# Modulated transformer trunk: mixed attention, causal attention and two MLPs

A Trainium2 kernel in Tile, and a series of changes to it. Each change is traced through the code, then its result is given.

The kernel runs 256 tokens of width 1024 as two blocks of 128 partitions through two attention stages, each followed by an MLP of 16 hidden chunks. Most weights stream by DMA into four raw slots in the order of a plan, and `split` turns those for `mm3` into a high part (scalar engine) and a low part (vector engine, or GpSimd for the `w_out` pieces), so that `mm3` forms a product from three matmuls. Attention steps are generators that `together` and `pipe` interleave, with PSUM tiles in tags `a` to `d` of two slots each. Tile derives data dependencies and gives slots at first writes; `later` shifts priorities, and `behind` adds pure ordering edges between instructions.

## The inputs

The reference program's inputs, by name, type and shape:

~~~text
x: float32 [1, 256, 1024]
c: float32 [1, 1024]
positions: int32 [1, 256]
ab_w_in: float32 [1, 1024, 1224]
ab_q_norm: float32 [1, 256]
ab_w_uq: float32 [1, 256, 512]
ab_w_uiq: float32 [1, 256, 512]
ab_sinks: float32 [1, 8]
ab_w_out: float32 [1, 1024, 1024]
c_w_in: float32 [1, 1024, 3072]
c_w_out: float32 [1, 1024, 1024]
ada_w: float32 [2, 2, 1024, 3072]
ada_b: float32 [2, 2, 3072]
ln_g: float32 [2, 2, 1024]
ln_b: float32 [2, 2, 1024]
mlp_w1: float32 [2, 1024, 4096]
mlp_w2: float32 [2, 4096, 1024]
~~~

## The kernel

This version passes the check below. Parts that the changes do not touch are left out, as marked.

~~~python
import math
from contextlib import ExitStack, contextmanager
import numpy as np
import concourse.bass as bass
import concourse.mybir as mybir
import concourse.tile as tile
from concourse._compat import with_exitstack
from concourse.masks import make_identity
F32 = mybir.dt.float32
BF16 = mybir.dt.bfloat16
F32R = mybir.dt.float32r
I32 = mybir.dt.int32
AF = mybir.ActivationFunctionType
ALU = mybir.AluOpType
P = 128
D = 1024
KT = 8
NB = 2
HD = 64
ALPHA = 4 ** 0.25
LN_EPS = 1e-5
RMS_EPS = 1e-6
NEG = -1e38
SENT = -2e38
BIG = 3e38
NTOP = 64
IW_SCALE = 8 ** -0.5 * 64 ** -0.5
S_ADAB, S_LNG, S_LNB, S_QN, S_SINK, S_INV, S_C, S_END = 0, 96, 128, 160, 162, 170, 202, 210
NRAW = 4
NSPLIT = 6
SPLITS_LATER, ADA_LATER, ROWS_LATER = 200, 300, 0
LATER = {("ci", 0, 0): -1000, ("ci", 0, 1): -1000, ("w2", 0, 15, 0): -300, ("w2", 0, 15, 1): -300, ("co", 1, 1): -300, ("wo", 2, 0): 400, ("ada", 1, 6): 600, ("ada", 1, 7): 600, "cM1": 30, "cO011": -300, "cO100": 100, "wO000": 60, "wO100": 120, "wO101": 60, "wO110": -40, "wY10": -80}
BEHIND = {("w1", 0, 1, 0): "moments0", ("w1", 0, 1, 1): "norm0", ("w2", 0, 0, 0): "norm0",
          **{("ci", j, part): "norm" for j in (2, 3) for part in range(2)}}
X_STEPS = ({8: 4, 9: 4}, 13), ({i: 1 for i in range(3, 11)}, 12)
DIRECT = {("ada", 0, 8): "wh", ("ada", 0, 9): "wh", ("ada", 0, 10): "wl", ("ada", 0, 11): "wl", ("ada", 1, 0): "wh", ("ada", 1, 1): "wl"}
BESIDE = {"a0": [2, 2, 2, 2], "a1": [2, 2, 2, 2], "b0": [2, 2, 0, 0], "b1": [1, 1, 1, 1], "c10": [3, 1, 1, 1]}
def cw_parts(value, bits, count):
    parts, rest = [], value
    for _ in range(count):
        e = math.floor(math.log2(abs(rest)))
        q = 2.0 ** (e - bits + 1)
        c = math.floor(rest / q) * q
        parts.append(c)
        rest -= c
    return parts
@with_exitstack
def trunk(ctx: ExitStack, tc, c, x, pos, small, ln, ada, w_g, w_g1, w_uq, w_out, c_in, c_out, w1, w2, out):
    nc = tc.nc
    const = ctx.enter_context(tc.tile_pool(name="const", bufs=1))
    wp = ctx.enter_context(tc.tile_pool(name="wp", bufs=NRAW))
    sp = ctx.enter_context(tc.tile_pool(name="sp", bufs=NSPLIT))
    hp = ctx.enter_context(tc.tile_pool(name="hp", bufs=1))
    work = ctx.enter_context(tc.tile_pool(name="work", bufs=1))
    psum = ctx.enter_context(tc.tile_pool(name="psum", bufs=1, space=bass.MemoryType.PSUM))
    def pa(name):
        return psum.tile([P, 512], F32, name=name, tag="a", bufs=2)
    def pb(name):
        return psum.tile([P, 512], F32, name=name, tag="b", bufs=2)
    def pc(name):
        return psum.tile([P, 512], F32, name=name, tag="c", bufs=2)
    def pd(name):
        return psum.tile([P, 512], F32, name=name, tag="d", bufs=2)
    def col(shape, name, bufs=4, dtype=F32):
        return work.tile(shape, dtype, name=name, tag=name, bufs=bufs)
    def by_tensor(key):
        return key[0] == "ada" and (key[1] == 0 and key[2] >= 8 or key[1] == 1 and key[2] < 6)
    @contextmanager
    def later(n):
        if not n:
            yield
            return
        at = tc.cur_priority
        tc.cur_priority = at + n
        yield
        tc.cur_priority = at + (tc.cur_priority - at - n)
    def ada_ss(i):
        return [("ada", i, k) for k in range(8)]
    def ada_g(i):
        return [("ada", i, 8 + j) for j in range(4)]
# ... lines 81 to 84 left out
    ).split()]
    def mlp_plan(l, more, room):
        more, p = list(more), [("w1", l, 0)]
        for i in range(16):
# ... lines 89 to 104 left out
    def direct():
        return sum(key[0] in ("g", "g1") or key in DIRECT for key in plan[state["taken"]:state["next"] + 1])
    def fill():
        while state["next"] < len(plan) and state["next"] < state["taken"] + NRAW + direct():
            key = plan[state["next"]]
            src = source[key[0]](*key[1:])
            if key[0] in ("g", "g1"):
                cuts, tag = ((0, 712, 1424), "wl") if key[0] == "g" else ((0, 1024), "wh")
                parts[key] = []
                for lo, hi in zip(cuts, cuts[1:]):
                    t = sp.tile([P, 1024], F32, name="w_" + key[0], tag=tag)[:, :hi - lo]
# ... lines 116 to 121 left out
            if key in DIRECT:
                parts[key] = [sp.tile([P, 1024], F32, name="w_ada", tag=DIRECT[key]) for _ in range(2)]
# ... lines 124 to 127 left out
            t = wp.tile([P, 2048], F32, name="w_" + "_".join(map(str, key)), tag="w")
# ... lines 129 to 134 left out
            state["next"] += 1
    def split(dh, dl, src, eng=nc.vector):
        state["cast"] = nc.scalar.copy(dh, src)
        return eng.tensor_sub(dl, src, dh.bitcast(F32))
    def take():
# ... lines 140 to 156 left out
        else:
            cuts = (0, 1024, 2048)
            parts[key] = []
            for part, (lo, hi) in enumerate(zip(cuts, cuts[1:])):
                if key in (("w1", 0, 0), ("w1", 1, 0), ("w2", 0, 15)):
                    wh, wl = (work.tile([P, 1024], F32R, name=n, tag="q4", bufs=5) for n in ("wh", "wl"))
# ... lines 163 to 166 left out
                elif key == ("ci", 0):
                    if lo == 0:
                        wh, wl = (work.tile([P, 1040], F32R, name=n, tag="vv", bufs=2)[:, :1024] for n in ("wh", "wl"))
                    else:
                        wh = sp.tile([P, 1024], F32R, name="wh", tag="wh")
                        wl = work.tile([P, 6, 256], F32R, name="wl", tag="keys").rearrange("p a k -> p (a k)")[:, :1024]
                else:
                    wh = sp.tile([P, 1024], F32R, name="wh", tag="wh")[:, :hi - lo]
                    wl = sp.tile([P, 1024], F32R, name="wl", tag="wl")[:, :hi - lo]
# ... lines 176 to 187 left out
        fill()
    def beside(count=1):
        while count > 0 and state["taken"] < len(plan):
            key = plan[state["taken"]]
            if key[0] != "ada" and key not in [("wo", j) for j in range(4)]:
                break
            count -= (key[0] == "ada") * (1 + by_tensor(key))
            take()
    def need(key):
        while place[key] >= state["taken"]:
            take()
        if by_tensor(key):
            ada_columns()
            ada_end()
        return parts.get(key)
    def ahead(count):
        while count and state["taken"] < len(plan):
            if plan[state["taken"]][0] != "ada":
                count -= 1
            take()
    def mm3(ps, a, b, start, stop):
        return [nc.tensor.matmul(ps, a[0], b[0], start=start, stop=False),
                nc.tensor.matmul(ps, a[0], b[1], start=False, stop=False),
                nc.tensor.matmul(ps, a[1], b[0], start=False, stop=stop)]
    crow = work.tile([1, 1040], F32, name="crow", tag="vv", bufs=2)[:, :D]
    nc.sync.dma_start(crow, c)
    sm = const.tile([P, S_END], F32, name="sm")
    nc.sync.dma_start(sm, small)
    posi = const.tile([P, NB], I32, name="posi")
    nc.sync.dma_start(posi, pos)
    early = {}
    def load_early(k):
        for j in range(2):
            early[k, j] = work.tile([P, D], F32, name="early", tag="q4", bufs=5)
            nc.sync.dma_start(early[k, j], ada[0, k, :, j * D:(j + 1) * D])
    xt = []
    for b in range(NB):
        t = const.tile([P, D], F32, name=f"x{b}")
# ... lines 226 to 229 left out
    ones = work.tile([1, 1040], F32, name="ones", tag="vv", bufs=2)[:, :P]
    nc.gpsimd.memset(ones, 1.0)
    cB = const.tile([P, D], F32, name="cB")
# ... lines 233 to 236 left out
    cT = const.tile([P, KT], F32, name="cT")
    nc.scalar.activation(cT, sm[:, S_C:S_C + KT], AF.Silu)
    ident = const.tile([P, P], F32, name="ident")
    make_identity(nc, ident)
    four = const.tile([P, 1], F32, name="four")
    nc.vector.tensor_reduce(out=four, in_=ident[:, ::32], op=ALU.add, axis=mybir.AxisListType.X)
    identb = const.tile([P, P], BF16, name="identb")
    nc.gpsimd.tensor_copy(identb, ident)
    mA = const.tile([P, 256], F32, name="mA")
    mC = const.tile([P, 256], F32, name="mC")
# ... lines 247 to 254 left out
    sel = const.tile([24, KT, P], BF16, name="sel")
# ... lines 256 to 259 left out
    mhalf = const.tile([P, 1], F32, name="mhalf")
    nc.gpsimd.memset(mhalf, -0.5)
    def rsqrt(dst, src):
        state["pow"] = nc.gpsimd.tensor_tensor(out=dst, in0=src, in1=mhalf, op=ALU.pow)
    nsink = const.tile([P, 8], F32, name="nsink")
    nc.gpsimd.tensor_scalar(nsink, sm[:, S_SINK:S_SINK + 8], -1.0, None, op0=ALU.mult)
    mods = [const.tile([P, 24], F32, name=f"mod{i}") for i in range(4)]
    facA = [const.tile([P, KT], F32, name=f"facA{i}") for i in range(4)]
    facB = [const.tile([P, KT], F32, name=f"facB{i}") for i in range(4)]
    def ada_bias(key, j):
        _, i, o = key
        ch = o + 8 * j if o < 8 else 2 * o + j
        return mods[i][:, ch:ch + 1], sm[:, S_ADAB + 24 * i + ch:S_ADAB + 24 * i + ch + 1]
    def ada_product(key, j, w):
        junk = work.tile([P, D], BF16, name="junk", tag="junk", bufs=1)
# ... lines 275 to 283 left out
    def behind(what, m):
        if what in state:
            tc.add_manual_dep(m.ins, state[what].ins.name, mybir.DependencyInfo(
                mybir.DependencyClass.NoSync, mybir.DependencyReason.DATA))
    def in_turn(m):
        behind("turn", m)
        state["turn"] = m
# ... lines 291 to 298 left out
    def ada_copy():
        ada_end()
        if state["rows"] is None:
            return
        (key, ps), state["rows"] = state["rows"], None
        rows = work.tile([P, 512], F32, name="adarows", tag="r2", bufs=8)[:, :256]
        behind("exp", nc.scalar.copy(rows, ps[:, :256]))
        state["copied"] = key, ps, rows
    def ada_columns():
        ada_end()
        ada_copy()
        if state["copied"] is None:
            return
        (key, ps, rows), state["copied"] = state["copied"], None
        for j in range(2):
            in_turn(nc.tensor.matmul(ps[:, 256 + j:257 + j], rows[:, j * P:(j + 1) * P], four, start=True, stop=True))
        state["columns"] = key, ps
    def ada_end():
        if state["columns"] is None:
            return
        (key, ps), state["columns"] = state["columns"], None
        _, i, o = key
        a, z, step = (o, o + 9, 8) if o < 8 else (2 * o, 2 * o + 2, 1)
        behind("least", nc.vector.tensor_add(mods[i][:, a:z:step], ps[:, 256:258],
                                             sm[:, S_ADAB + 24 * i + a:S_ADAB + 24 * i + z:step]))
        ada_factors(key)
    done = set()
    def ada_factors(key):
        _, i, o = key
        done.add((i, o))
        if i and o < 8 and all((i, k) in done for k in range(8)) or i == 0 and o < 8:
            a, z = (o, o + 1) if i == 0 else (0, 8)
            m = mods[i]
            if i == 0:
                nc.vector.tensor_scalar_add(facA[0][:, a:z], m[:, 8 + a:8 + z], 1.0)
            else:
                g = sm[:, S_LNG + 8 * (i - 1) + a:S_LNG + 8 * (i - 1) + z]
                bb = sm[:, S_LNB + 8 * (i - 1) + a:S_LNB + 8 * (i - 1) + z]
                nc.vector.scalar_tensor_tensor(facA[i][:, a:z], in0=m[:, 8 + a:8 + z], scalar=1.0, in1=g,
                                               op0=ALU.add, op1=ALU.mult)
                nc.vector.scalar_tensor_tensor(facB[i][:, a:z], in0=m[:, 8 + a:8 + z], scalar=1.0, in1=bb,
                                               op0=ALU.add, op1=ALU.mult)
                nc.vector.tensor_add(facB[i][:, a:z], facB[i][:, a:z], m[:, a:z])
    def row_bcast(cols, name):
        pt = col([P, 3, KT], "bc3", 2, BF16)
        rest = col([P, KT], "bcrest", 2)
        nc.gpsimd.tensor_copy(pt[:, 0], cols)
        nc.gpsimd.tensor_sub(rest, cols, pt[:, 0])
        nc.gpsimd.tensor_copy(pt[:, 1], rest)
# ... lines 348 to 351 left out
        rows = work.tile([24, P], BF16, name="bcrows", tag="bcrows", bufs=2)
        nc.scalar.copy(rows, ps[:24, :P])
        r = const.tile([P, D], F32, name=name, tag=name, bufs=1)
# ... lines 355 to 360 left out
    def gate_row(i):
        need(("ada", i, 11))
        gc = col([P, KT], "gcol", 2)
        nc.vector.tensor_scalar_add(gc, mods[i][:, 16:24], 1.0)
        return row_bcast(gc, "gateB")
    def ln_rows(i):
        t = [const.tile([P, D], F32, name=n, tag=n, bufs=1) for n in ("lngB", "lnbB")]
        for j in range(2):
            nc.sync.dma_start(t[j], ln[j, i:i + 1].to_broadcast([P, D]))
        return t
    def new_hT():
        return [hp.tile([P, KT, 256], F32R, name=n, tag=n) for n in ("hTh", "hTl")]
    def modulate(src, b, i, hT):
        for h in range(2):
            ps = pc("ps_mod")
            for j in range(4):
                k = 4 * h + j
                nc.tensor.transpose(ps[:, j * P:(j + 1) * P], src[:, k * P:(k + 1) * P], ident)
            t = work.tile([P, 4, P], F32, name="h32", tag="r2", bufs=8)
            for j in range(4):
                k = 4 * h + j
                if (h == 0 or b == 0) and not (i == 2 and b == h == 0 and j > 1):
                    nc.scalar.activation(t[:, j], ps[:, j * P:(j + 1) * P], AF.Identity,
                                         bias=facB[i][:, k:k + 1], scale=facA[i][:, k:k + 1])
                else:
                    nc.vector.tensor_scalar(t[:, j], ps[:, j * P:(j + 1) * P], facA[i][:, k:k + 1],
                                            facB[i][:, k:k + 1], op0=ALU.mult, op1=ALU.add)
            split(hT[0][:, 4 * h:4 * h + 4, b * P:(b + 1) * P], hT[1][:, 4 * h:4 * h + 4, b * P:(b + 1) * P], t)
    def project(ps, hT, b, pieces, n=512):
        per = KT // 4
        for k in range(KT):
            wh, wl = need(pieces[k // 4])[k // per % 2]
            s = slice((k % per) * n, (k % per + 1) * n)
            q = slice(b * P, (b + 1) * P)
            mm3(ps[:, :n], (hT[0][:, k, q], hT[1][:, k, q]), (wh[:, s], wl[:, s]), k == 0, k == KT - 1)
    def rope(src, heads, b, dsts, eng=nc.vector):
        t1 = work.tile([P, 8, HD], F32, name="rope1", tag="r2", bufs=8)[:, :heads]
        t2 = work.tile([P, 8, HD], F32, name="rope2", tag="r2", bufs=8)[:, :heads]
        cs = cosT[:, b:b + 1, :].to_broadcast([P, heads, HD])
        lo = sinT[:, b:b + 1, :32].to_broadcast([P, heads, 32])
        hi = sinT[:, b:b + 1, 32:].to_broadcast([P, heads, 32])
        eng.tensor_mul(t1, src, cs)
        eng.tensor_mul(t2[:, :, :32], src[:, :, 32:], lo)
        eng.tensor_mul(t2[:, :, 32:], src[:, :, :32], hi)
        for d, view in dsts:
            state["vector"] = eng.tensor_add(d, view(t1), view(t2))
    plain = lambda t: t
    def evac(ps, n=512):
        t = work.tile([P, 512], F32, name="evac", tag="r2", bufs=8)
        nc.scalar.copy(t[:, :n], ps[:, :n])
        return t
    def heads_of(t):
        return t.rearrange("p (h d) -> p h d", d=HD)
    def to_T(srcs, dst):
        ps = pc("ps_T")
        for j, s in enumerate(srcs):
            nc.tensor.transpose(ps[:, j * P:(j + 1) * P], s, ident)
        for d, rows in dst:
            nc.scalar.copy(d[rows], ps[rows, :len(srcs) * P].rearrange("p (n q) -> p n q", q=P))
    def attend(b, qT, kT, vv, mask, y, apart, sinks, side=""):
        nk = P * (b + 1)
        negm = col([P, 8], "negm")
        room = iter(BESIDE.get(side, [3] * 4 if apart else [0] * 4))
        head = lambda p, half: half * 4 + p if apart else 2 * p + half
        heads = "p (h q) -> p h q" if apart else "p (q h) -> p h q"
        for p0 in (0, 2):
            pv = pd("ps_pv")
            for half in range(2):
                ada_copy()
                pipe.append(half_step(b, p0, half, qT, kT, vv, mask, y, heads, head, sinks, negm, pv))
                advance()
                count = next(room)
                beside(count) if count else ada_columns()
                yield
    pipe = []
    def advance():
        for s in pipe[::-1]:
            if next(s, pipe) is pipe:
                pipe.remove(s)
    def drain():
        while pipe:
            advance()
    def half_step(b, p0, half, qT, kT, vv, mask, y, heads, head, sinks, negm, pv):
        nk = P * (b + 1)
        ps = pb("ps_s")
        pr = work.tile([P, 2, 256], F32, name="prob", tag="prob", bufs=3)
        for j in range(2):
            in_turn(nc.tensor.matmul(ps[:, j * 256:j * 256 + nk], qT[:, p0 + j, b * P:(b + 1) * P],
                                     kT(p0 + j, half)[:, :nk], start=True, stop=True))
        for j in range(2):
            hd = head(p0 + j, half)
            state["least"] = nc.vector.tensor_tensor_reduce(
                out=pr[:, j, :nk], in0=ps[:, j * 256:j * 256 + nk], in1=mask, scale=-(HD ** -0.5),
                scalar=(nsink[:, hd:hd + 1] if sinks else BIG), op0=ALU.add, op1=ALU.min,
                accum_out=negm[:, hd:hd + 1])
            state["exp"] = nc.scalar.activation(pr[:, j, :nk], pr[:, j, :nk], AF.Exp, bias=negm[:, hd:hd + 1], scale=-1.0)
        yield
        pt = pc("ps_pt")
        for j in range(2):
            for kb in range(b + 1):
                o = (j * (b + 1) + kb) * P
                in_turn(nc.tensor.transpose(pt[:, o:o + P], pr[:, j, kb * P:(kb + 1) * P], ident))
        flat = work.tile([P, 512], F32, name="probT", tag="probT", bufs=2)[:, :2 * nk]
        nc.scalar.copy(flat, pt[:, :2 * nk])
        yield
        for j in range(2):
            for kb in range(b + 1):
                o = (j * (b + 1) + kb) * P
                i = 2 * half + j
                in_turn(nc.tensor.matmul(pv[:, i * 65:(i + 1) * 65], flat[:, o:o + P], vv(kb, head(p0 + j, half)),
                                         start=(kb == 0), stop=(kb == b)))
        yield
        if half == 0:
            return
        pv = pv[:, :260].rearrange("p (h j e) -> p h j e", h=2, j=2)
        den = col([P, 2, 2, 1], "den")
        if sinks:
            ex = col([P, 2, 2], "sinkexp")
            nc.vector.tensor_sub(ex, *(t.rearrange(heads, h=2)[:, :, p0:p0 + 2] for t in (negm, nsink)))
            nc.scalar.activation(ex, ex, AF.Exp)
            nc.vector.tensor_tensor(out=den[:, :, :, 0], in0=pv[:, :, :, 64], in1=ex, op=ALU.add)
            nc.vector.reciprocal(den, den)
        else:
            nc.vector.reciprocal(den, pv[:, :, :, 64:65])
        yv = y.rearrange(heads.replace("q)", "q d)").replace("h)", "h d)") + " d", h=2, d=HD)[:, :, p0:p0 + 2, :]
        nc.vector.tensor_mul(yv, pv[:, :, :, :64], den.to_broadcast([P, 2, 2, HD]))
    def together(*gens):
        gens = list(gens)
        while gens:
            for g in list(gens):
                if next(g, gens) is gens:
                    gens.remove(g)
    def y_half(y, yT, h):
        ps = pc("ps_yT")
        for j in range(4):
            nc.tensor.transpose(ps[:, j * P:(j + 1) * P], y[:, (4 * h + j) * P:(4 * h + j + 1) * P], ident)
        t = evac(ps)
        split(yT[0][:, 4 * h:4 * h + 4], yT[1][:, 4 * h:4 * h + 4], t.rearrange("p (n q) -> p n q", q=P))
    def new_yT(b):
        hi = work.tile([P, KT, P], F32R, name="yTh", tag="q4", bufs=5)
        if b == 0:
            return hi, work.tile([P, KT, P], F32R, name="yTl", tag="q4", bufs=5)
        lo = work.tile([P, 1040], F32R, name="yTl", tag="vv", bufs=2)[:, :D]
        return hi, lo.rearrange("p (n q) -> p n q", n=KT)
    def out_part(ps, yT, key, kq, start, stop):
        halves = need(key)
        for k in range(4):
            wh, wl = halves[k // 2]
            s = slice((k % 2) * 512, (k % 2 + 1) * 512)
            kt = 4 * kq + k
            mm3(ps, (yT[0][:, kt], yT[1][:, kt]), (wh[:, s], wl[:, s]), start and k == 0, stop and k == 3)
    def new_z():
        return work.tile([P, D], F32, name="z", tag="w4", bufs=2), col([P, 2, 6], "stats")
    def residual(b, h, ps, gB, zst):
        z, st = zst
        s = slice(h * 512, (h + 1) * 512)
        m = nc.vector.tensor_mul(z[:, s], ps, gB[:, s])
        nc.vector.scalar_tensor_tensor(z[:, s], in0=xt[b][:, s], scalar=ALPHA, in1=z[:, s], op0=ALU.mult, op1=ALU.add)
        return m, nc.vector.bn_stats(st[:, h], z[:, s])
    def moments(st):
        mv = col([P, 2], "mv")
        nc.vector.bn_aggr(mv, st.rearrange("p a s -> p (a s)"))
        rs = col([P, 1], "rs")
        state["moments"] = nc.vector.tensor_scalar_add(rs, mv[:, 1:2], LN_EPS)
        rsqrt(rs, rs)
        return mv, rs
    def norm(b, zst):
        z, st = zst
        mv, rs = moments(st)
        state["moments%d" % b] = state["moments"]
        for h in range(2):
            s = slice(h * 512, (h + 1) * 512)
            m = nc.vector.tensor_scalar(z[:, s], z[:, s], mv[:, 0:1], rs, op0=ALU.subtract, op1=ALU.mult)
            state["norm"] = state["norm%d" % b] = m
    def new_x(zs, gb):
        for b in range(NB):
            for h in range(2):
                s = slice(h * 512, (h + 1) * 512)
                behind("vector", nc.vector.tensor_mul(xt[b][:, s], zs[b][0][:, s], gb[0][:, s]))
                yield
                behind("vector", nc.vector.tensor_add(xt[b][:, s], xt[b][:, s], gb[1][:, s]))
                yield
    def renew(finish, gb, i):
        need(("ada", i, 7))
        zs = [new_z() for b in range(NB)]
        hT = new_hT()
        for b in range(NB):
            finish(b, zs[b])
            norm(b, zs[b])
            if b == 0:
                behind("moments", firsts[-1][1])
            ahead(1)
            modulate(zs[b][0], b, i, hT)
        return hT, new_x(zs, gb)
    xT = [work.tile([P, 4, 256], F32, name=f"xT{h}", tag="w4", bufs=2) for h in range(2)]
    for h in range(2):
        for b in range(NB):
            to_T([xt[b][:, (4 * h + j) * P:(4 * h + j + 1) * P] for j in range(4)], [(xT[h][:, :, b * P:(b + 1) * P], slice(0, P))])
    g0, g2 = ([f(n) for b in range(NB)] for f, n in ((pb, "ps_g0"), (pd, "ps_g2")))
    g1 = [pa("ps_g1") for b in range(NB)]
    def group(ps, b, k, hk, s):
        w = need(("g", k // 2))[k % 2]
        nc.tensor.matmul(ps[b][:, :s.stop - s.start], hk[:, b * P:(b + 1) * P], w[:, s], start=k == 0, stop=k == KT - 1)
    for k in range(KT):
        if k < 2:
            for j in range(2):
                ada_product(("ada", 0, k), j, early[k, j])
        else:
            need(("ada", 0, k))
        if k == 0:
            h32 = hp.tile([P, KT, 256], F32, name="h32", tag="hTh")
# ... lines 572 to 583 left out
    posf = const.tile([P, NB], F32, name="posf")
    m = nc.vector.tensor_copy(posf, posi)
    tc.add_manual_dep(m.ins, state[("ada", 0, 1), 1].ins.name, mybir.DependencyInfo(
        mybir.DependencyClass.NoSync, mybir.DependencyReason.DATA))
    ang = const.tile([P, NB, 32], F32, name="ang")
    for b in range(NB):
        nc.vector.tensor_scalar_mul(ang[:, b], sm[:, S_INV:S_INV + 32], posf[:, b:b + 1])
    kk = const.tile([P, NB, 32], F32, name="kk")
# ... lines 592 to 598 left out
    cosT = const.tile([P, NB, HD], F32, name="cosT")
    sinT = const.tile([P, NB, HD], F32, name="sinT")
# ... lines 601 to 607 left out
    warm = const.tile([P, 1], F32, name="warm")
    nc.scalar.activation(warm, cosT[:, 0, :1], AF.Exp)
    acc, g0 = g0, work.tile([P, 1040], F32, name="g0", tag="vv", bufs=2)
# ... lines 611 to 615 left out
    pair = work.tile([P, 4, 256], F32, name="pair", tag="pair")
    mB, cqT = pair[:, :2], pair[:, 2:]
    keys = work.tile([P, 6, 256], F32, name="keys", tag="keys")
# ... lines 619 to 622 left out
    iw = work.tile([P, NB, 8], F32, name="iw")
    vB = work.tile([P, NB, 65], F32, name="vB")
    vA = work.tile([P, NB, 2, 65], F32, name="vA")
    nc.gpsimd.memset(vB[:, :, 64:], 1.0)
    nc.gpsimd.memset(vA[:, :, :, 64:], 1.0)
    for b in range(NB):
        t = g0[b]
        sq = work.tile([P, D], BF16, name="junk", tag="junk", bufs=1)
# ... lines 631 to 635 left out
        cqn = work.tile([P, 256], F32, name="cqn", tag="prob2", bufs=2)
# ... lines 637 to 643 left out
    for b in range(NB):
        t = g0[b]
        q = slice(b * P, (b + 1) * P)
        kd = work.tile([P, 4, 2, HD], F32, name="kd", tag="r2", bufs=8)[:, :2]
# ... lines 648 to 660 left out
    def q4(name):
        return work.tile([P, 4, 256], F32, name=name, tag="q4", bufs=5)
    def to_qT(qf, dst, b):
        n = P // len(dst)
        to_T([qf[:, j * P:(j + 1) * P] for j in range(4)],
             [(d[:, :, b * P:(b + 1) * P], slice(i * n, (i + 1) * n)) for i, d in enumerate(dst)])
    iqT, aqT = q4("iqT"), q4("aqT")
    bqT = work.tile([P, 1040], F32, name="bqT", tag="vv", bufs=2)[:, :1024].rearrange("p (n q) -> p n q", n=4)
# ... lines 669 to 676 left out
    def b_rope(ps, dst, b):
        qr = work.tile([P, 8, HD], F32, name="qr", tag="r2", bufs=8)
        rope(heads_of(ps), 8, b, [(qr, plain)])
        to_qT(qr.rearrange("p h d -> p (h d)"), dst, b)
    def a_rope(ps, b):
        qr = work.tile([P, 4, 2, HD], F32, name="qr", tag="r2", bufs=8)
        rope(heads_of(ps), 8, b, [(qr.rearrange("p q h d -> p h q d"), hf)])
        to_qT(qr.rearrange("p q h d -> p (q h d)"), [aqT], b)
    def a_krope(t, b):
        kr = work.tile([P, 8, HD], F32, name="kr", tag="r2", bufs=8)
        rope(heads_of(t[:, :P]), 2, b, [(kr[:, :2], plain)])
        nc.vector.tensor_copy(vA[:, b, :, :64], heads_of(t[:, P:256]))
        ps = pc("ps_T")
        nc.tensor.transpose(ps[:, :P], kr[:, :2].rearrange("p h d -> p (h d)"), ident)
        for half in range(2):
            rows = slice(half * HD, (half + 1) * HD)
            nc.scalar.copy(akT[half][rows, b * P:(b + 1) * P], ps[rows, :P])
    def index(b):
        nk = P * (b + 1)
        m = mC[:, P:] if b == 0 else mC
        sc = work.tile([P, 256], F32, name="score", tag="prob2", bufs=2)
        first = True
        for p0 in (0, 2):
            for half in range(2):
                ps = pb("ps_i")
                rl = work.tile([P, 2, 256], F32, name="rl", tag="prob", bufs=3)
# ... lines 703 to 706 left out
                for j in range(2):
                    hd = 2 * (p0 + j) + half
                    nc.vector.scalar_tensor_tensor(sc[:, :nk], in0=rl[:, j, :nk], scalar=iw[:, b, hd:hd + 1],
                                                   in1=(m if first else sc[:, :nk]), op0=ALU.mult, op1=ALU.add)
                    first = False
        return sc
    def select(b, sc):
        nk = P * (b + 1)
        m = mC[:, P:] if b == 0 else mC
        for r in range(NTOP // 8):
            mx = col([P, 8], "mx")
            nc.vector.max(out=mx, in_=sc[:, :nk])
            nc.vector.match_replace(out=sc[:, :nk], in_to_replace=mx, in_values=sc[:, :nk], imm_value=SENT)
            if r % 2 and r < NTOP // 8 - 1:
                yield
        nc.vector.scalar_tensor_tensor(mB[:, b, :nk], in0=m, scalar=SENT, in1=sc[:, :nk], op0=ALU.add, op1=ALU.subtract)
    ys = [work.tile([P, D], F32, name=f"y{b}", tag="w4", bufs=2) for b in range(NB)]
    def a_prep(b):
        a_krope(ak[b], b)
        a_rope(aq[b], b)
    def a_side(b):
        yield from attend(b, aqT, lambda p, half: akT[half], lambda kb, hd: vA[:, kb, hd // 4], mA[:, P:] if b == 0 else mA,
                          ys[b][:, :512], True, True, "a%d" % b)
    def b_side(b):
        yield from attend(b, bqT, lambda p, half: bkT[half], lambda kb, hd: vB[:, kb], mB[:, b, :P * (b + 1)], ys[b][:, 512:],
                          False, False, "b%d" % b)
    scores = [None, None]
    def index_keys(b):
        scores[b] = index(b)
    def steps(*todo):
        for f, *args in todo:
            with later(LATER.get(names[f] + str(args[0]), 0)):
                f(*args)
            yield
    def iq(b):
        b_rope(b_queries(1, b), [iqT], b)
    def bq(b):
        b_rope(b_queries(0, b), [bqT], b)
# ... lines 745 to 751 left out
    def pick(b):
        if b not in picks:
            picks[b] = select(b, scores[b])
        next(picks[b], None)
# ... lines 756 to 762 left out
    def mixed_out(ys, name, i, first, second, under_first, under_second, after):
        yT, accs, zs, got = [None, None], {}, {}, {}
        got["ln"] = ln_rows(i)
        def step(s):
            op, *n = s
            b = int(n[0]) if n else 0
            if op in todo:
                with later(LATER.get(s, 0)):
                    todo[op](b)
            if op == "Y":
                if n[1] == "0":
                    yT[b] = new_yT(b)
                with later(LATER.get(name[0] + s, 0)):
                    y_half(ys[b], yT[b], int(n[1]))
                if n[1] == "1":
                    zs[b] = new_z()
            elif op == "O":
                h, kq = int(n[1]), int(n[2])
                if (b, h) not in accs:
                    accs[b, h] = pa("ps_out")
                need((name, 2 * h + kq))
                with later(LATER.get(name[0] + s, 0)):
                    out_part(accs[b, h], yT[b], (name, 2 * h + kq), kq, kq == 0, kq == 1)
            elif op == "G":
                with later(LATER.get(name[0] + s, 0)):
                    got["gate"] = gate_row(i)
            elif op == "R":
                with later(LATER.get(name[0] + s, 0)):
                    residual(b, int(n[1]), accs[b, int(n[1])], got["gate"], zs[b])
            elif op == "N":
                with later(LATER.get(name[0] + s, 0)):
                    norm(b, zs[b])
            elif op == "M":
                if b == 0:
                    need(("ada", i + 1, 7))
                    got["h"] = new_hT()
                with later(LATER.get(name[0] + s, -100)):
                    modulate(zs[b][0], b, i + 1, got["h"])
        def go(todo):
            for group in todo.split("|"):
                for s in group.split():
                    step(s)
                yield
        together(first, go(under_first))
        together(second, go(under_second))
        while lates:
            behind("least", lates.pop())
        drain()
        together(go(after))
        def rest():
            step("M1")
            return new_x([zs[0], zs[1]], got["ln"])
        return got["h"], rest
    hT, rest = mixed_out(ys, "wo", 0, side(st[4]), side(st[5]),
                         "s1 Y00 | s1 | s1 O000 Y10 | O100",
                         "G | | Y01 O001 R00",
                         "O010 O011 R01 N0 Y11 | M0 O101 | O110 R10 | O111 R11 | N1")
    def mlp(l, hT, rest, rows):
        held = l == 0
        steps, at = X_STEPS[l]
        acc = [[(pd if b else pa)("ps_m2") for h in range(2)] for b in range(NB)]
        us = {}
        def first(i):
            halves = need(("w1", l, i))
            ps = pb("ps_m1")
            for f in range(2):
                for k in range(KT):
                    wh, wl = halves[k // 4]
                    s = slice((k % 4) * 256 + f * P, (k % 4) * 256 + (f + 1) * P)
                    mm3(ps[:, f * 256:(f + 1) * 256], (wh[:, s], wl[:, s]), (hT[0][:, k], hT[1][:, k]), k == 0, k == KT - 1)
            r = work.tile([P, 512], F32, name="relu", tag="r2", bufs=8)
            uh = work.tile([P, 512], F32R, name="uh", tag="r2", bufs=8)
            ul = work.tile([P, 512], F32R, name="ul", tag="r2", bufs=8)
# ... lines 836 to 841 left out
        def first_tokens(i, b):
# ... lines 843 to 849 left out
            r = work.tile([P, 512], F32, name="relu", tag="r2", bufs=8)
            if b == 0:
                us[i] = [work.tile([P, 512], F32R, name=n, tag="r2", bufs=8) for n in ("uh", "ul")]
# ... lines 853 to 857 left out
            split(*(u.rearrange("p (f t) -> p f t", f=2)[:, :, q] for u in us[i]),
                  r[:, 256:].rearrange("p (f t) -> p f t", f=2))
        def second(i, b, h):
            halves = need(("w2", l, i))
            for f in range(2):
                s = slice(f * 256 + b * P, f * 256 + (b + 1) * P)
                wh, wl = halves[f]
                o = slice(h * 512, (h + 1) * 512)
                for m in mm3(acc[b][h], (us[i][0][:, s], us[i][1][:, s]), (wh[:, o], wl[:, o]),
                             i == 0 and f == 0, i == 15 and f == 1):
                    if i > 13 or b and i == 13:
                        behind("last", m)
                        state["last"] = m
# ... lines 871 to 876 left out
        for i in range(16):
            if i >= 1:
                need(("w2", l, i - 1))
            if held and i == 15:
                need(("w2", l, i))
                ahead(2)
            if i > 1:
                first(i)
            if held and i == 15:
                for cast, low in firsts:
                    behind("cast", cast)
                    behind("vector", low)
            if i == at:
                gB, gb = rows()
            for _ in range(steps.get(i, 0)):
                next(more)
            if i < 15:
                need(("w1", l, i + 1))
            if 1 <= i < 15:
                for b in range(NB):
                    for h in range(2):
                        if not (b and i == 14):
                            second(i - 1, b, h)
        need(("w2", l, 15))
        def finish(b, zst):
            for i in range(14 - b, 15) if held or not b else ():
                for h in range(2):
                    second(i, b, h)
            for h in range(2):
                for i in range(13, 16) if b and not held else (15,):
                    second(i, b, h)
                m, done = residual(b, h, acc[b][h], gB, zst)
                behind("norm" if held and b else None if held else "done", m)
                state["done"] = done
        return finish, gb
    finish, gb = mlp(0, hT, rest, lambda: (gate_row(1), ln_rows(1)))
    hT, more = renew(finish, gb, 2)
    ys = [work.tile([P, D], F32, name=f"y{b}", tag="w4", bufs=2) for b in range(NB)]
    def c_project(g, got):
        qT = q4("cqT_")
        kT = [q4("ckT_"), work.tile([P, 4 + 2 * g, 256], F32, name="ckT_", tag=("pair", "keys")[g])[:, :4]]
        for half in range(2):
            nc.gpsimd.memset(kT[half][(1 - half) * HD:(2 - half) * HD], 0.0)
        vv = work.tile([P, 1040], F32, name="vv", tag="vv", bufs=2)
        vv = vv.rearrange("p (b h e) -> p b h e", b=NB, h=8)
        got += [qT, kT, vv]
        nc.gpsimd.memset(vv[:, :, :, 64:], 1.0)
        def products(part, b):
            ps = (pd if g == 0 and b else pa)("ps_c")
            project(ps, hT, b, [("ci", 6 * g + 2 * part), ("ci", 6 * g + 2 * part + 1)])
            if part == 2:
                nc.scalar.copy(vv[:, b, :, :64], heads_of(ps))
            else:
                b_rope(ps, ([qT], kT)[part], b)
        for part, b in ([(0, 0), (1, 0), (0, 1), (1, 1)] if g == 0 else [(0, 0), (0, 1), (1, 0), (1, 1)]) + [(2, 0), (2, 1)]:
            products(part, b)
            if b == 1:
                ahead(1)
            if g == 0 and (part, b) != (0, 0):
                for _ in range(2):
                    next(more, None)
            yield
    def c_attend(g, got, blocks=range(NB)):
        qT, kT, vv = got
        for b in blocks:
            yield from attend(b, qT, lambda p, half: kT[half][:, p], lambda kb, hd: vv[:, kb, hd], mC[:, P:] if b == 0 else mC,
                              ys[b][:, g * 512:(g + 1) * 512], False, False, "c%d%d" % (g, b))
    got = [[], []]
    together(c_project(0, got[0]))
    together(c_attend(0, got[0]), c_project(1, got[1]))
    hT, rest = mixed_out(ys, "co", 2, c_attend(1, got[1], [0]), c_attend(1, got[1], [1]),
                         "| | Y00 | | O000 | | Y10",
                         "G | O100 | Y01 O001 R00 | O010 | O011 R01 | N0",
                         "Y11 O101 O110 R10 O111 R11 N1 M0")
    finish, gb = mlp(1, hT, rest, lambda: (gate_row(3), ln_rows(3)))
    zs = [new_z() for b in range(NB)]
    for b in range(NB):
        finish(b, zs[b])
        z = zs[b][0]
        mv, rs = moments(zs[b][1])
        for s in (slice(0, 512), slice(512, D)):
            nc.vector.scalar_tensor_tensor(z[:, s], in0=z[:, s], scalar=mv[:, 0:1], in1=gb[0][:, s],
                                           op0=ALU.subtract, op1=ALU.mult)
        cuts = (0, 512, 768, D) if b else (0, 512, D)
        for q, lo, hi in zip((nc.sync, nc.scalar, nc.sync), cuts, cuts[1:]):
            nc.vector.scalar_tensor_tensor(xt[b][:, lo:hi], in0=z[:, lo:hi], scalar=rs, in1=gb[1][:, lo:hi],
                                           op0=ALU.mult, op1=ALU.add)
            q.dma_start(out[b * P:(b + 1) * P, lo:hi], xt[b][:, lo:hi])
def _ktiles(w, cols):
    k = w.shape[0] // P
    return w[:, cols].reshape(k, P, -1).transpose(1, 0, 2).reshape(P, -1)
def _layout(a):
# ... lines 969 to 973 left out
    small = [lane(a["ada_b"].reshape(-1)), lane(a["ln_g"].reshape(-1)), lane(a["ln_b"].reshape(-1)),
             lane(a["ab_q_norm"][0]), np.broadcast_to(a["ab_sinks"], (P, 8)),
             np.broadcast_to((10000.0 ** (-np.arange(0, HD, 2, dtype=np.float32) / np.float32(HD))).astype(np.float32)[None], (P, 32)),
             lane(a["c"].reshape(-1))]
    arrs["ln"] = np.stack([a["ln_g"].reshape(4, D), a["ln_b"].reshape(4, D)])
    arrs["small"] = np.concatenate(small, axis=1)
    aw = a["ada_w"].reshape(4, D, 3 * D).transpose(0, 2, 1)
    pairs = [c for k in range(8) for c in (k, 8 + k)] + list(range(16, 24))
    arrs["ada"] = aw.reshape(4, 24, P, D)[:, pairs].reshape(4, 12, 2, P, D).transpose(0, 1, 3, 2, 4).reshape(4, 12, P, 2 * D)
    for i, o in [(0, o) for o in range(8, 12)] + [(1, o) for o in range(6)]:
        m = a["ada_w"].reshape(4, D, 24, P)[i][:, pairs[2 * o:2 * o + 2]].reshape(D, 2 * P)
        arrs["ada"][i, o] = _ktiles(m, slice(None))
    w = a["ab_w_in"][0]
    halves = lambda m: np.stack([m[:, :m.shape[1] // 2], m[:, m.shape[1] // 2:]])
    arrs["w_g"] = np.concatenate([w[:, 768:], w[:, 512:768]], axis=1).reshape(4, 2, P, 712).transpose(0, 2, 1, 3).reshape(4, P, -1)
    arrs["w_g1"] = _ktiles(w, slice(0, 512)).reshape(P, 4, 1024).transpose(1, 0, 2)
    arrs["w_uq"] = _ktiles(np.concatenate([a["ab_w_uq"][0], a["ab_w_uiq"][0]], axis=1), slice(None))
    proj = lambda m, n: np.concatenate([halves(_ktiles(m, slice(s, s + 512))) for s in n])
    arrs["w_out"] = proj(a["ab_w_out"][0], (0, 512))
    arrs["c_in"] = proj(a["c_w_in"][0], (0, 1024, 2048, 512, 1536, 2560))
    arrs["c_out"] = proj(a["c_w_out"][0], (0, 512))
    arrs["w1"] = np.stack([np.stack([_ktiles(m, slice(256 * i, 256 * i + 256)) for i in range(16)]) for m in a["mlp_w1"]])
    arrs["w2"] = a["mlp_w2"].reshape(2, 16, 2, P, D).transpose(0, 1, 3, 2, 4).reshape(2, 16, P, 2 * D)
    return {k: np.ascontiguousarray(v) for k, v in arrs.items()}
def kernel(**inputs):
# ... lines 999 to 1002 left out
    args = {k: nc.dram_tensor(f"in_{k}_dram", v.shape, mybir.dt.from_np(v.dtype), kind="ExternalInput").ap()
            for k, v in arrs.items()}
    o = nc.dram_tensor("out_0_dram", (NB * P, D), F32, kind="ExternalOutput").ap()
# ... lines 1006 to 1010 left out
~~~

## The check

Each version is built for the chip and then run in the instruction-level simulator with its race detector on. The run must end, and the outputs must be finite and agree with the reference within bounds. A version can fail by a data race (a PSUM bank conflict among them), a semaphore race, a deadlock, NaN or inf, wrong values, a read of memory that it has not written, or a refusal by the build. The simulator fills memory that was never written with NaN and refuses most reads of bytes that still belong to an earlier tile. Tile gives a tile its slot at its first write; tiles of one tag take their slots in the order in which the code first writes them, while other ready work may be reordered; a deadlock over slots is found when the kernel is built.

## Change 1, to the kernel above

~~~diff
--- before.py
+++ after.py
@@ -1,5 +1,6 @@
 import math
 from contextlib import ExitStack, contextmanager
+from itertools import islice
 import numpy as np
 import concourse.bass as bass
 import concourse.mybir as mybir
@@ -29,7 +30,7 @@
 NRAW = 4
 NSPLIT = 6
 SPLITS_LATER, ADA_LATER, ROWS_LATER = 200, 300, 0
-LATER = {("ci", 0, 0): -1000, ("ci", 0, 1): -1000, ("w2", 0, 15, 0): -300, ("w2", 0, 15, 1): -300, ("co", 1, 1): -300, ("wo", 2, 0): 400, ("ada", 1, 6): 600, ("ada", 1, 7): 600, "cM1": 30, "cO011": -300, "cO100": 100, "wO000": 60, "wO100": 120, "wO101": 60, "wO110": -40, "wY10": -80}
+LATER = {("ci", 0, 0): -1000, ("ci", 0, 1): -1000, ("w2", 0, 15, 0): -300, ("w2", 0, 15, 1): -300, ("co", 1, 1): -300, ("wo", 2, 0): 400, ("ada", 1, 6): 600, ("ada", 1, 7): 600, "cM1": 30, "cV": 40, "cO011": -300, "cO100": 100, "wO000": 60, "wO100": 120, "wO101": 60, "wO110": -40, "wY10": -80}
 BEHIND = {("w1", 0, 1, 0): "moments0", ("w1", 0, 1, 1): "norm0", ("w2", 0, 0, 0): "norm0",
           **{("ci", j, part): "norm" for j in (2, 3) for part in range(2)}}
 X_STEPS = ({8: 4, 9: 4}, 13), ({i: 1 for i in range(3, 11)}, 12)
@@ -379,13 +380,14 @@
             t = work.tile([P, 4, P], F32, name="h32", tag="r2", bufs=8)
             for j in range(4):
                 k = 4 * h + j
-                if (h == 0 or b == 0) and not (i == 2 and b == h == 0 and j > 1):
+                if j < 2 if i == 2 and b == 0 else h == 0 or b == 0:
                     nc.scalar.activation(t[:, j], ps[:, j * P:(j + 1) * P], AF.Identity,
                                          bias=facB[i][:, k:k + 1], scale=facA[i][:, k:k + 1])
                 else:
                     nc.vector.tensor_scalar(t[:, j], ps[:, j * P:(j + 1) * P], facA[i][:, k:k + 1],
                                             facB[i][:, k:k + 1], op0=ALU.mult, op1=ALU.add)
-            split(hT[0][:, 4 * h:4 * h + 4, b * P:(b + 1) * P], hT[1][:, 4 * h:4 * h + 4, b * P:(b + 1) * P], t)
+            state["split"] = split(hT[0][:, 4 * h:4 * h + 4, b * P:(b + 1) * P],
+                                   hT[1][:, 4 * h:4 * h + 4, b * P:(b + 1) * P], t)
     def project(ps, hT, b, pieces, n=512):
         per = KT // 4
         for k in range(KT):
@@ -548,9 +550,15 @@
             finish(b, zs[b])
             norm(b, zs[b])
             if b == 0:
-                behind("moments", firsts[-1][1])
+                behind("norm", firsts[1][1])
             ahead(1)
+            m = state["cast"]
             modulate(zs[b][0], b, i, hT)
+            if b == 0:
+                behind("cast", m)
+                for _, low in firsts[2:]:
+                    behind("split", low)
+                state["firsts"] = firsts[-1][1]
         return hT, new_x(zs, gb)
     xT = [work.tile([P, 4, 256], F32, name=f"xT{h}", tag="w4", bufs=2) for h in range(2)]
     for h in range(2):
@@ -783,6 +791,9 @@
                 need((name, 2 * h + kq))
                 with later(LATER.get(name[0] + s, 0)):
                     out_part(accs[b, h], yT[b], (name, 2 * h + kq), kq, kq == 0, kq == 1)
+            elif op == "V":
+                with later(LATER[name[0] + s]):
+                    next(second)
             elif op == "G":
                 with later(LATER.get(name[0] + s, 0)):
                     got["gate"] = gate_row(i)
@@ -885,7 +896,7 @@
             if held and i == 15:
                 for cast, low in firsts:
                     behind("cast", cast)
-                    behind("vector", low)
+                behind("vector", firsts[0][1])
             if i == at:
                 gB, gb = rows()
             for _ in range(steps.get(i, 0)):
@@ -906,7 +917,7 @@
                 for i in range(13, 16) if b and not held else (15,):
                     second(i, b, h)
                 m, done = residual(b, h, acc[b][h], gB, zst)
-                behind("norm" if held and b else None if held else "done", m)
+                behind("firsts" if held and b else None if held else "done", m)
                 state["done"] = done
         return finish, gb
     finish, gb = mlp(0, hT, rest, lambda: (gate_row(1), ln_rows(1)))
@@ -943,9 +954,10 @@
                               ys[b][:, g * 512:(g + 1) * 512], False, False, "c%d%d" % (g, b))
     got = [[], []]
     together(c_project(0, got[0]))
-    together(c_attend(0, got[0]), c_project(1, got[1]))
+    second = c_project(1, got[1])
+    together(c_attend(0, got[0]), islice(second, 5))
     hT, rest = mixed_out(ys, "co", 2, c_attend(1, got[1], [0]), c_attend(1, got[1], [1]),
-                         "| | Y00 | | O000 | | Y10",
+                         "V | | Y00 | | O000 | | Y10",
                          "G | O100 | Y01 O001 R00 | O010 | O011 R01 | N0",
                          "Y11 O101 O110 R10 O111 R11 N1 M0")
     finish, gb = mlp(1, hT, rest, lambda: (gate_row(3), ln_rows(3)))
~~~

The change defers the last step of `c_project(1, got[1])` to a new `V` step in `mixed_out`, changes which engine scales part of `modulate`, and re-ties the `firsts` splits. Two things are to be checked: whether `next(second)` inside `step` advances the projection that writes `vv[:, 1]` before `c_attend` reads it, and whether the edges that `behind` adds around `firsts` and `modulate` form no cycle.

`mixed_out` takes parameters `first, second`, and `step` is nested inside it. In the `co` call the parameter `second` is `c_attend(1, got[1], [1])`. `c_project(1, got[1])` has six products, and `islice(second, 5)` resumes it five times, the last being `products(2, 0)`. In the `V` step `next(second)` resolves to the parameter, so it starts the attention of block 1. The outer generator is never resumed, and `products(2, 1)` is never issued.

`nc.scalar.copy(vv[:, b, :, :64], heads_of(ps))` therefore runs for `b` 0 only, and the memset fills column 64 alone. `half_step` of block 1 reads `vv[:, kb, hd]` with `kb` 1: 65 columns, 64 of them unwritten. The two `vv` tiles follow `wh` and `wl` of the first half of `("ci", 0)` in that tag's two slots, so the unwritten bytes still belong to one of these weight tiles. A chip would use weights as values.

The `behind` edges run from `norm` and `modulate` of block 0 to weight splits, which only later projections read, and from the last of `firsts` to `residual` of block 1. They close no circle; the unwritten half of `vv` decides.

Verdict: it reads memory that it has not written, or goes out of bounds.

Result: the version read memory that it had not written, or went out of bounds.

~~~text
RuntimeError: Attempt to read data for sbuf tensor vv_3656 (id: 644) accessed memory that's potentially conflicting with
  - wh_3152 (line 170, id: 569)
~~~

## Change 2, to the kernel above

~~~diff
--- before.py
+++ after.py
@@ -379,13 +379,14 @@
             t = work.tile([P, 4, P], F32, name="h32", tag="r2", bufs=8)
             for j in range(4):
                 k = 4 * h + j
-                if (h == 0 or b == 0) and not (i == 2 and b == h == 0 and j > 1):
+                if j < 2 if i == 2 and b == 0 else h == 0 or b == 0:
                     nc.scalar.activation(t[:, j], ps[:, j * P:(j + 1) * P], AF.Identity,
                                          bias=facB[i][:, k:k + 1], scale=facA[i][:, k:k + 1])
                 else:
                     nc.vector.tensor_scalar(t[:, j], ps[:, j * P:(j + 1) * P], facA[i][:, k:k + 1],
                                             facB[i][:, k:k + 1], op0=ALU.mult, op1=ALU.add)
-            split(hT[0][:, 4 * h:4 * h + 4, b * P:(b + 1) * P], hT[1][:, 4 * h:4 * h + 4, b * P:(b + 1) * P], t)
+            state["split"] = split(hT[0][:, 4 * h:4 * h + 4, b * P:(b + 1) * P],
+                                   hT[1][:, 4 * h:4 * h + 4, b * P:(b + 1) * P], t)
     def project(ps, hT, b, pieces, n=512):
         per = KT // 4
         for k in range(KT):
@@ -548,9 +549,15 @@
             finish(b, zs[b])
             norm(b, zs[b])
             if b == 0:
-                behind("moments", firsts[-1][1])
+                behind("norm", firsts[1][1])
             ahead(1)
+            m = state["cast"]
             modulate(zs[b][0], b, i, hT)
+            if b == 0:
+                behind("cast", m)
+                for _, low in firsts[2:]:
+                    behind("split", low)
+                state["firsts"] = firsts[-1][1]
         return hT, new_x(zs, gb)
     xT = [work.tile([P, 4, 256], F32, name=f"xT{h}", tag="w4", bufs=2) for h in range(2)]
     for h in range(2):
@@ -885,7 +892,7 @@
             if held and i == 15:
                 for cast, low in firsts:
                     behind("cast", cast)
-                    behind("vector", low)
+                behind("vector", firsts[0][1])
             if i == at:
                 gB, gb = rows()
             for _ in range(steps.get(i, 0)):
@@ -899,15 +906,13 @@
                             second(i - 1, b, h)
         need(("w2", l, 15))
         def finish(b, zst):
-            for i in range(14 - b, 15) if held or not b else ():
+            if held and b:
                 for h in range(2):
+                    second(13, b, h)
+            for h in range(2):
+                for i in (14, 15):
                     second(i, b, h)
-            for h in range(2):
-                for i in range(13, 16) if b and not held else (15,):
-                    second(i, b, h)
-                m, done = residual(b, h, acc[b][h], gB, zst)
-                behind("norm" if held and b else None if held else "done", m)
-                state["done"] = done
+                residual(b, h, acc[b][h], gB, zst)
         return finish, gb
     finish, gb = mlp(0, hT, rest, lambda: (gate_row(1), ln_rows(1)))
     hT, more = renew(finish, gb, 2)
@@ -922,7 +927,7 @@
         got += [qT, kT, vv]
         nc.gpsimd.memset(vv[:, :, :, 64:], 1.0)
         def products(part, b):
-            ps = (pd if g == 0 and b else pa)("ps_c")
+            ps = pa("ps_c")
             project(ps, hT, b, [("ci", 6 * g + 2 * part), ("ci", 6 * g + 2 * part + 1)])
             if part == 2:
                 nc.scalar.copy(vv[:, b, :, :64], heads_of(ps))
@@ -950,18 +955,30 @@
                          "Y11 O101 O110 R10 O111 R11 N1 M0")
     finish, gb = mlp(1, hT, rest, lambda: (gate_row(3), ln_rows(3)))
     zs = [new_z() for b in range(NB)]
-    for b in range(NB):
-        finish(b, zs[b])
+    halves = [slice(0, 512), slice(512, D)]
+    def beside_vector(b, s, mv, rs, after=None):
+        nb = col([P, 1], "nb")
         z = zs[b][0]
-        mv, rs = moments(zs[b][1])
-        for s in (slice(0, 512), slice(512, D)):
-            nc.vector.scalar_tensor_tensor(z[:, s], in0=z[:, s], scalar=mv[:, 0:1], in1=gb[0][:, s],
-                                           op0=ALU.subtract, op1=ALU.mult)
-        cuts = (0, 512, 768, D) if b else (0, 512, D)
-        for q, lo, hi in zip((nc.sync, nc.scalar, nc.sync), cuts, cuts[1:]):
-            nc.vector.scalar_tensor_tensor(xt[b][:, lo:hi], in0=z[:, lo:hi], scalar=rs, in1=gb[1][:, lo:hi],
-                                           op0=ALU.mult, op1=ALU.add)
-            q.dma_start(out[b * P:(b + 1) * P, lo:hi], xt[b][:, lo:hi])
+        nc.vector.scalar_tensor_tensor(nb, in0=mv[:, 0:1], scalar=-1.0, in1=rs, op0=ALU.mult, op1=ALU.mult)
+        nc.scalar.activation(z[:, s], z[:, s], AF.Identity, bias=nb, scale=rs)
+        m = nc.gpsimd.tensor_mul(xt[b][:, s], z[:, s], gb[0][:, s])
+        if after:
+            tc.add_manual_dep(m.ins, after.ins.name, mybir.DependencyInfo(
+                mybir.DependencyClass.NoSync, mybir.DependencyReason.DATA))
+        nc.gpsimd.tensor_add(xt[b][:, s], xt[b][:, s], gb[1][:, s])
+        (nc.scalar if after else nc.sync).dma_start(out[b * P:(b + 1) * P, s], xt[b][:, s])
+    finish(0, zs[0])
+    first = moments(zs[0][1])
+    beside_vector(0, slice(0, 672), *first)
+    finish(1, zs[1])
+    mv, rs = moments(zs[1][1])
+    beside_vector(0, slice(672, D), *first, after=state["pow"])
+    for s in halves:
+        z = zs[1][0]
+        nc.vector.scalar_tensor_tensor(z[:, s], in0=z[:, s], scalar=mv[:, 0:1], in1=gb[0][:, s],
+                                       op0=ALU.subtract, op1=ALU.mult)
+        nc.vector.scalar_tensor_tensor(xt[1][:, s], in0=z[:, s], scalar=rs, in1=gb[1][:, s], op0=ALU.mult, op1=ALU.add)
+        nc.sync.dma_start(out[P:, s], xt[1][:, s])
 def _ktiles(w, cols):
     k = w.shape[0] // P
     return w[:, cols].reshape(k, P, -1).transpose(1, 0, 2).reshape(P, -1)
@@ -980,7 +997,7 @@
     aw = a["ada_w"].reshape(4, D, 3 * D).transpose(0, 2, 1)
     pairs = [c for k in range(8) for c in (k, 8 + k)] + list(range(16, 24))
     arrs["ada"] = aw.reshape(4, 24, P, D)[:, pairs].reshape(4, 12, 2, P, D).transpose(0, 1, 3, 2, 4).reshape(4, 12, P, 2 * D)
-    for i, o in [(0, o) for o in range(8, 12)] + [(1, o) for o in range(6)]:
+    for i, o in [(0, o) for o in range(8, 12)] + [(1, o) for o in range(8)]:
         m = a["ada_w"].reshape(4, D, 24, P)[i][:, pairs[2 * o:2 * o + 2]].reshape(D, 2 * P)
         arrs["ada"][i, o] = _ktiles(m, slice(None))
     w = a["ab_w_in"][0]
~~~

The change re-ties the `firsts` splits, regroups the products in `finish`, spreads the final normalisation over three engines, and lays out two more `ada` blocks with `_ktiles`. Two things are to be checked: whether every `second(i, b, h)` is added once to `acc[b][h]` in both layers, and whether the layout of `arrs["ada"][1, 6]` and `arrs["ada"][1, 7]` matches the path `by_tensor` picks for them.

The loop in `mlp` skips `second(i - 1, b, h)` when `b and i == 14`. When `finish` starts, block 0 has chunks 0 to 13 and block 1 has 0 to 12. Both blocks then get `for i in (14, 15)`. Chunk 13 of block 1 stands under `if held and b:`, and `held = l == 0`. In layer 1 `acc[1][h]` thus sums 15 of 16 chunks, without 256 of 4096 hidden units, and `residual` carries that into output rows 128 to 255.

`by_tensor` still asks for `key[2] < 6`, so `("ada", 1, 6)` and `("ada", 1, 7)` take the product path. Each half of its blocks holds the D weights of one output on each partition, as `aw` lays them out. `_ktiles` instead puts input rows on partitions and 256 outputs along each k-tile. Columns 6, 14, 7 and 15 of `mods[1]` become sums over wrong weights, which spoils `facA[1]` and `facB[1]`.

This second fault acts earlier in the dataflow, on both blocks. Neither breaks a build or memory rule, so both first show in the compared values.

Verdict: it gives wrong values.

Result: the version gave wrong values.

~~~text
output 0 (1, 256, 1024): relative error 7.581e-02 (under 2e-2 is asked for); farthest at (0, 183, 363): -0.26189014315605164 for 0.3530188500881195
~~~

## Change 3, to the kernel above

~~~diff
--- before.py
+++ after.py
@@ -379,13 +379,14 @@
             t = work.tile([P, 4, P], F32, name="h32", tag="r2", bufs=8)
             for j in range(4):
                 k = 4 * h + j
-                if (h == 0 or b == 0) and not (i == 2 and b == h == 0 and j > 1):
+                if j < 2 if i == 2 and b == 0 else h == 0 or b == 0:
                     nc.scalar.activation(t[:, j], ps[:, j * P:(j + 1) * P], AF.Identity,
                                          bias=facB[i][:, k:k + 1], scale=facA[i][:, k:k + 1])
                 else:
                     nc.vector.tensor_scalar(t[:, j], ps[:, j * P:(j + 1) * P], facA[i][:, k:k + 1],
                                             facB[i][:, k:k + 1], op0=ALU.mult, op1=ALU.add)
-            split(hT[0][:, 4 * h:4 * h + 4, b * P:(b + 1) * P], hT[1][:, 4 * h:4 * h + 4, b * P:(b + 1) * P], t)
+            state["split"] = split(hT[0][:, 4 * h:4 * h + 4, b * P:(b + 1) * P],
+                                   hT[1][:, 4 * h:4 * h + 4, b * P:(b + 1) * P], t)
     def project(ps, hT, b, pieces, n=512):
         per = KT // 4
         for k in range(KT):
@@ -547,10 +548,9 @@
         for b in range(NB):
             finish(b, zs[b])
             norm(b, zs[b])
+            modulate(zs[b][0], b, i, hT)
             if b == 0:
-                behind("moments", firsts[-1][1])
-            ahead(1)
-            modulate(zs[b][0], b, i, hT)
+                ahead(1)
         return hT, new_x(zs, gb)
     xT = [work.tile([P, 4, 256], F32, name=f"xT{h}", tag="w4", bufs=2) for h in range(2)]
     for h in range(2):
@@ -719,7 +719,8 @@
             nc.vector.match_replace(out=sc[:, :nk], in_to_replace=mx, in_values=sc[:, :nk], imm_value=SENT)
             if r % 2 and r < NTOP // 8 - 1:
                 yield
-        nc.vector.scalar_tensor_tensor(mB[:, b, :nk], in0=m, scalar=SENT, in1=sc[:, :nk], op0=ALU.add, op1=ALU.subtract)
+        nc.vector.tensor_scalar(sc[:, :nk], sc[:, :nk], -2e38, NEG, op0=ALU.is_gt, op1=ALU.mult)
+        nc.vector.tensor_add(mB[:, b, :nk], sc[:, :nk], m)
     ys = [work.tile([P, D], F32, name=f"y{b}", tag="w4", bufs=2) for b in range(NB)]
     def a_prep(b):
         a_krope(ak[b], b)
@@ -805,8 +806,6 @@
                 yield
         together(first, go(under_first))
         together(second, go(under_second))
-        while lates:
-            behind("least", lates.pop())
         drain()
         together(go(after))
         def rest():
@@ -814,9 +813,9 @@
             return new_x([zs[0], zs[1]], got["ln"])
         return got["h"], rest
     hT, rest = mixed_out(ys, "wo", 0, side(st[4]), side(st[5]),
-                         "s1 Y00 | s1 | s1 O000 Y10 | O100",
-                         "G | | Y01 O001 R00",
-                         "O010 O011 R01 N0 Y11 | M0 O101 | O110 R10 | O111 R11 | N1")
+                         "s1 Y00 | s1 | s1 | | O000 Y10 | | | O100",
+                         " | G | Y01 O001 | O010 O011 | R01 | R00",
+                         "Y11 O101 | O110 R10 | | O111 N0 | R11 | M0 | N1")
     def mlp(l, hT, rest, rows):
         held = l == 0
         steps, at = X_STEPS[l]
@@ -885,7 +884,7 @@
             if held and i == 15:
                 for cast, low in firsts:
                     behind("cast", cast)
-                    behind("vector", low)
+                behind("vector", firsts[0][1])
             if i == at:
                 gB, gb = rows()
             for _ in range(steps.get(i, 0)):
@@ -906,7 +905,7 @@
                 for i in range(13, 16) if b and not held else (15,):
                     second(i, b, h)
                 m, done = residual(b, h, acc[b][h], gB, zst)
-                behind("norm" if held and b else None if held else "done", m)
+                behind("firsts" if held and b else None if held else "done", m)
                 state["done"] = done
         return finish, gb
     finish, gb = mlp(0, hT, rest, lambda: (gate_row(1), ln_rows(1)))
~~~

The change reorders the `wo` steps of `mixed_out`, rebuilds `mB` with a comparison, moves `ahead(1)` after `modulate`, and drops several ordering edges. Two things are to be checked: whether the `ps_out` tiles of tag `a` can still be freed in turn with `R01` written before `R00`, and whether `mB` equals `m` at the chosen keys and excludes all others.

Tag `a` has two slots, and `ps_out` tiles are first written in the order `O000`, `O100`, `O010`, `O110`. `accs[0, 1]` therefore waits for a release, and `R00` is the last reader of `accs[0, 0]`. `R00` writes `z[:, 0:512]` and `st[:, 0]`; `R01` writes the other half of each. No data and no `behind` edge puts `R00` after `R01`. `R00` is ready after `O001` and the gate, while `R01` waits for `O010` and `O011`, so `R00` is scheduled first, makes the first write of `z`, and frees the slot for `O010`. `R01` then frees the one for `O110`. `N0` is written after both.

`match_replace` stores `SENT`, the same -2e38 that `ALU.is_gt` compares with. A chosen key gives 0 times `NEG`, so `mB` equals `m` there. Any other key lies above `SENT` and gets -1e38 plus `m`, finite, which the exponential takes to 0.

The dropped edges are `NoSync` ordering only, while Tile tracks the data. Weights not taken by `ahead(1)` are taken by `need` in `project`.

Verdict: it passes the check.

Result: the version passed the check.

## Change 4, on top of change 3

~~~diff
--- before.py
+++ after.py
@@ -1,5 +1,6 @@
 import math
 from contextlib import ExitStack, contextmanager
+from itertools import islice
 import numpy as np
 import concourse.bass as bass
 import concourse.mybir as mybir
@@ -33,6 +34,7 @@
 BEHIND = {("w1", 0, 1, 0): "moments0", ("w1", 0, 1, 1): "norm0", ("w2", 0, 0, 0): "norm0",
           **{("ci", j, part): "norm" for j in (2, 3) for part in range(2)}}
 X_STEPS = ({8: 4, 9: 4}, 13), ({i: 1 for i in range(3, 11)}, 12)
+C_LAST = (2, 60)
 DIRECT = {("ada", 0, 8): "wh", ("ada", 0, 9): "wh", ("ada", 0, 10): "wl", ("ada", 0, 11): "wl", ("ada", 1, 0): "wh", ("ada", 1, 1): "wl"}
 BESIDE = {"a0": [2, 2, 2, 2], "a1": [2, 2, 2, 2], "b0": [2, 2, 0, 0], "b1": [1, 1, 1, 1], "c10": [3, 1, 1, 1]}
 def cw_parts(value, bits, count):
@@ -942,7 +944,14 @@
                               ys[b][:, g * 512:(g + 1) * 512], False, False, "c%d%d" % (g, b))
     got = [[], []]
     together(c_project(0, got[0]))
-    together(c_attend(0, got[0]), c_project(1, got[1]))
+    def c_second():
+        g = c_project(1, got[1])
+        yield from islice(g, 5)
+        for _ in range(C_LAST[0]):
+            yield
+        with later(C_LAST[1]):
+            next(g)
+    together(c_attend(0, got[0]), c_second())
     hT, rest = mixed_out(ys, "co", 2, c_attend(1, got[1], [0]), c_attend(1, got[1], [1]),
                          "| | Y00 | | O000 | | Y10",
                          "G | O100 | Y01 O001 R00 | O010 | O011 R01 | N0",
~~~

The change wraps `c_project(1, got[1])` in `c_second`, which runs five steps, yields twice more, and then runs the last step at a shifted priority. Two things are to be checked: whether `products(2, 1)` is still issued once, so `vv[:, 1]` is written before `c_attend(1, got[1], [1])` reads it, and whether the split weights of `("ci", 10)` and `("ci", 11)` keep their slots until that step.

For `g` 1 the products run (0,0), (0,1), (1,0), (1,1), (2,0), (2,1), each followed by a `yield`. `islice(g, 5)` ends after (2,0), two bare yields follow, and `next(g)` runs (2,1) and stops at its `yield`. `c_second` thus yields seven times and issues `products(2, 1)` once, on its eighth resumption. `c_attend(0, got[0])` yields eight times, and `together` returns only when both are exhausted. `vv[:, 1]` is therefore written in the code before `mixed_out` first advances an attention of group 1, and Tile keeps that read after the write.

After `products(2, 0)`, `("ci", 10)` and `("ci", 11)` are both already taken, so the later `need` returns the same `parts`. Tile releases a tile after all its accessors, which include the matmuls of (2,1). Those weights hold four of six slots in `wh` and in `wl`. `BESIDE` has no `c00` or `c01`, so `c_attend(0, ...)` takes no weight between the two products. `ahead(1)` follows (2,1), and `ps_c` uses tag `a`, which this attention does not.

Verdict: it passes the check.

Result: the version passed the check.
